# A change to a kernel

A Trainium2 kernel in raw Bass. Each change is traced through the code before it is run; then its result is given, and at the end why.

## The inputs

From the reference program:

~~~python
D_MODEL = 1024
BATCH = 1
SEQ = 1024
DEPTH = 1
N_META = 16
GRID_W = 64
HEAD_DIM = 64
N_Q_HEADS = 8
N_KV_HEADS = 2
GQA_GROUP = N_Q_HEADS // N_KV_HEADS
ATTN_WIDTH = N_Q_HEADS * HEAD_DIM
KV_WIDTH = N_KV_HEADS * HEAD_DIM
FOURIER_GROUPS = 8
FOURIER_GROUP_DIM = 64
FOURIER_WIDTH = FOURIER_GROUPS * FOURIER_GROUP_DIM
MIX_WIDTH = FOURIER_WIDTH + ATTN_WIDTH
IN_WIDTH = 2 * FOURIER_WIDTH + ATTN_WIDTH + 2 * KV_WIDTH + ATTN_WIDTH
SPLIT_POINTS = (FOURIER_WIDTH, 2 * FOURIER_WIDTH, 2 * FOURIER_WIDTH + ATTN_WIDTH,
                2 * FOURIER_WIDTH + ATTN_WIDTH + KV_WIDTH,
                2 * FOURIER_WIDTH + ATTN_WIDTH + 2 * KV_WIDTH)
Q_BLOCK = 128
ROPE_THETA = 10000.0
AXIS_ROT_DIM = HEAD_DIM // 2
AXIS_N_FREQ = AXIS_ROT_DIM // 2
EPS = 1e-6
PLE_DIM = 256
D_MIX = D_MODEL
RET_HEADS = 4
RET_HEAD_DIM = 128
RET_WIDTH = RET_HEADS * RET_HEAD_DIM
RET_CHUNK = 128
MLA_HEADS = 8
MLA_NOPE_DIM = 64
MLA_ROPE_DIM = 32
MLA_V_DIM = 64
MLA_Q_LORA = 384
def setup_inputs(seed=0):
    out = dict(first_inputs(seed))
    for name, value in second_inputs(seed + 1).items():
        if name != "x":
            out[name + "_2"] = value
    return out
def setup_inputs(seed=0):
    import zlib
    import numpy as np
    out = dict(_drawn_inputs(seed))
    spreads = {}
    factors = {'b_fmix': 3.725,
     'q_norm_g': 8.0,
     'k_norm_g': 8.0,
     'mla_q_norm_2': 7.703,
     'mla_kv_norm_2': 5.123,
     'ple_norm_2': 3.581,
     'b_ple_gate_2': 8.0,
     'ret_gn_w_2': 8.0}
    for name, (base, spread) in spreads.items():
        noise = np.random.default_rng([zlib.crc32(name.encode()), seed]).standard_normal(out[name].shape)
        drawn = base * np.exp(spread * noise) if base else spread * noise
        out[name] = __import__('jax').numpy.asarray(drawn.astype(out[name].dtype))
    for name, factor in factors.items():
        out[name] = (out[name] * factor).astype(out[name].dtype)
    return out
~~~

## The kernel

This version passes the check below. Parts that the changes do not touch are left out, as marked.

~~~python
from contextlib import ExitStack
import numpy as np
import concourse.bass as bass
from concourse import mybir
F32 = mybir.dt.float32
F32R = mybir.dt.float32r
BF16 = mybir.dt.bfloat16
I32 = mybir.dt.int32
ALU = mybir.AluOpType
ACT = mybir.ActivationFunctionType
AX = mybir.AxisListType
P = 128
# ... lines 13 to 29 left out
MQK = 96
# ... lines 31 to 52 left out
class Tok:
# ... lines 54 to 60 left out
    def value(self, loop):
        if self.loop is None:
            return self.off, 0
        n = self.loop.incs[self.q]
        if self.loop is loop:
# ... lines 66 to 76 left out
class At:
# ... lines 78 to 81 left out
    def value(self, loop):
        return self.const, (self.step if loop is not None else 0)
# ... lines 84 to 89 left out
class Program:
# ... lines 91 to 117 left out
    def emit(self, name, eng):
        q = self.q[name]
        def run(ops, loop, i):
            for op in ops:
# ... lines 122 to 127 left out
                for w in waits:
                    if w is not None:
# ... lines 130 to 135 left out
                if mark is not None:
# ... lines 137 to 140 left out
class Slot:
    def __init__(self, tok=None):
        self.free = tok
        self.outer = self.later = None
    def waits(self):
        if self.free is not None or self.later is None:
            return [self.free]
        return [self.outer, self.later]
    def enter(self):
        self.outer, self.later, self.free = self.free, Later(), None
    def leave(self):
        if self.free is None:
# ... lines 153 to 156 left out
def two_block_kernel(nc, xT, pT, pos, slabs, cols, squares, rope1, dft, wf, cd, outT):
    with ExitStack() as ctx:
# ... lines 159 to 214 left out
        COS3 = at("cos3", [P, T], F32, 132)
        SIN3 = at("sin3", [P, T], F32, 136)
# ... lines 217 to 238 left out
        QKS = [[at(f"qks{j}{n}", [P, T], F32R, (67 if j == 0 else 92) + 4 * n) for n in range(4)] for j in range(2)]
        VS2 = [at(f"vs2{j}", [P, 8, P], F32R, 83 + 4 * j) for j in range(2)]
# ... lines 241 to 244 left out
        MQ = at("mq", [P, T], F32, 188)
        MKV = at("mkv", [P, T], F32, 192)
        MT1 = at("mt1", [P, T], F32, 136)
# ... lines 248 to 261 left out
        PL = at("pl", [P, 2, T], F32R, 140)
# ... lines 263 to 269 left out
        A, B, C, Dp = range(4)
        s_q = {n: sem(f"s_{n}") for n in ("sp", "act", "pool", "pe", "dve")}
        s_raw = [sem(f"s_raw{j}") for j in range(2)]
        s_split = sem("s_split")
# ... lines 274 to 286 left out
        def copy_(o, i, *w, scale=1.0):
            return act(lambda e, k: e.activation(r(o, k), r(i, k), ACT.Copy, scale=scale), *w)
        def fun(f, o, i, *w, scale=1.0, bias=0.0, acc=None):
            if acc is None:
                return act(lambda e, k: e.activation(r(o, k), r(i, k), f, scale=scale, bias=bias), *w)
            return act(lambda e, k: e.activation(r(o, k), r(i, k), f, scale=scale, bias=bias, accum_out=acc), *w)
        def tt(o, a, b, op, *w, q="dve"):
            return do(q, lambda e, k: e.tensor_tensor(r(o, k), r(a, k), r(b, k), op), *w,
                      *(own(o, a, b) if q == "dve" else []))
        def ts(o, a, s1, op0, *w, s2=None, op1=None, q="dve"):
            if op1 is None:
# ... lines 298 to 323 left out
        MUL, ADD, SUB, MAX = ALU.mult, ALU.add, ALU.subtract, ALU.max
# ... lines 325 to 329 left out
        def slab_split(s, step):
# ... lines 331 to 336 left out
            do("pool", lambda e, k: e.tensor_tensor(WL[j][:, :], RAW[:, j, :], WH[j][:, :], SUB), h,
# ... lines 338 to 352 left out
        def project(s, step, blocks, xh, xl, outs, *w, xw=None, m=P, last=True, start=True, stop=True):
# ... lines 354 to 357 left out
            for bi, (blk, kt) in enumerate(blocks):
                wh, wl = WH[j][:, blk * P:blk * P + m], WL[j][:, blk * P:blk * P + m]
                for pas, (lw, xx) in enumerate(((wh, xh), (wh, xl), (wl, xh))):
                    for oi, (o, c0, cn) in enumerate(outs):
# ... lines 362 to 364 left out
                        if pas < 2 and oi == 0 and xw is not None:
# ... lines 366 to 373 left out
        def both(p):
            return PS[p][:, :, :].rearrange("p a b -> p (a b)")
        ps = [Slot() for _ in range(4)]
# ... lines 377 to 384 left out
        def sums(tile, pair, w, meta=None, square=None):
            sq = SQC[:, 1, :] if square is None else square
# ... lines 387 to 389 left out
            if meta is not None:
                t = mm(PS[meta][:, 0, 0:META], sq, tile[:, T:L], True, True, *ps[meta].waits())
            return t
        def rstd(rs, pair, n, *w, meta=None):
            a = fun(ACT.Sqrt, rs[:, 0:T], both(pair), *w, scale=1.0 / n, bias=col("eps"))
            if meta is not None:
# ... lines 396 to 398 left out
            return recip(rs[:, 0:L if meta is not None else T], rs[:, 0:L if meta is not None else T], a)
        def split_tile(hi, lo, src, tmp, w):
            h = copy_(hi, src, w)
            return h, tt(lo, src, hi, SUB, h)
# ... lines 403 to 411 left out
        def squares_to_psum(tiles, waits, tmp, pair, meta, width):
            n = len(tiles)
            free = [None, None]
            for j in range(n):
# ... lines 416 to 421 left out
                if meta is not None:
# ... lines 423 to 429 left out
        free = [None, None]
        for kt in range(KT):
            n_ = stt(TMP[2 + kt % 2][:, :], X[:, kt, :], col("norm_g", kt), RS[:, :], MUL, MUL, t_rs, w_cols,
                     free[kt % 2])
            xw[0][kt] = copy_(XH[:, kt, :], TMP[2 + kt % 2][:, :], n_)
            free[kt % 2] = xw[1][kt] = tt(XL[:, kt, :], TMP[2 + kt % 2][:, :], XH[:, kt, :], SUB, xw[0][kt])
# ... lines 436 to 440 left out
        pair_meta = [(A, C), (B, Dp)]
        ft_zero = dve(lambda e, k: e.memset(FT[:, :, L:L + 2], 0.0), xw[1][KT - 1])
        def f_in():
            for j in range(2):
# ... lines 445 to 447 left out
                a = vcopy(lambda k, j=j: FT[:, k * 2 + j, META:L], both(p), t)
# ... lines 449 to 451 left out
        ft_done = ps[B].free
# ... lines 453 to 457 left out
        def turn(t, p, pm, meta, g, width):
            a = copy_(raw[:, 0:T], both(p), t, *S_raw.waits())
            ps[p].free = a
            if meta:
                a = copy_(raw[:, T:L], pm, t)
# ... lines 463 to 469 left out
            v = tt(t1[:, 0:width], t1[:, 0:width], t2[:, 0:width], ADD, v)
# ... lines 471 to 479 left out
        t = project(S_IN1 + 4, 0, full, xh, xl, halves(A) + [(PS[C][:, 0, 0:META], T, META)],
                    *ps[A].waits(), *ps[C].waits(), xw=xw)
        a, b_, v_ = turn(t, A, PS[C][:, 0, 0:META], True, "k_g", L)
        ps[C].free = a
        t = project(S_IN1 + 5, 0, full, xh, xl, halves(B) + [(PS[Dp][:, 1, 0:META], T, META)],
                    *ps[B].waits(), *ps[Dp].waits())
        t_v = copy_(V1[:, 0:T], both(B), t)
        t_v = copy_(V1[:, T:L], PS[Dp][:, 1, 0:META], t)
        ps[B].free = ps[Dp].free = t_v
        t_k = norm_heads(b_, v_, C, Dp, K1[:, :], L)
        def q_tiles():
            t = project(S_IN1 + 6, 2, full, xh, xl, halves(A), *ps[A].waits())
            _, b0, v0 = turn(t, A, None, False, "q_g", T)
            t = project(S_IN1 + 7, 2, full, xh, xl, halves(B), *ps[B].waits())
            norm_heads(b0, v0, C, None, lambda k: Q1[:, k * 2, :], T)
            _, b1, v1 = turn(t, B, None, False, "q_g", T)
# ... lines 496 to 499 left out
        def gates():
            for j in range(2):
                p = (A, B)[j]
                t = project(S_IN1 + 10 + j, 2, full, xh, xl, halves(p), *ps[p].waits())
                a = fun(ACT.Tanh, TMP[j][:, 0:T], both(p), t, *S_th[j].waits(), scale=0.5)
                g = stt(lambda k, j=j: GT[:, k * 2 + j, :], TMP[j][:, 0:T], 1.0, both(p), ADD, MUL, a)
                S_th[j].free = ps[p].free = g
        loop(4, ps + S_th, gates)
        t_gates = ps[B].free
# ... lines 509 to 513 left out
        f1 = tt(FE[:, :, 0:NM], FT[:, :, 0:NM], FT[:, :, L:L - NM:-1], ADD, t_gates, ft_done, ft_zero)
        f2 = tt(FO[:, :, 0:NM], FT[:, :, 0:NM], FT[:, :, L:L - NM:-1], SUB)
        z = dve(lambda e, k: e.memset(WBD[:, :, :, :], 0.0), f1)
        for a in range(2):
            t = mm(PS[A][:, a, :], CD[:, a, :], WF[:, :], True, True, *ps[A].waits(), w_wf, w_cd)
        for a in range(2):
            for h in range(2):
                rows = slice(64 * h, 64 * h + 64)
                c = dcopy(WBD[rows, a, :, 64 * h:64 * h + 64],
                          PS[A][rows, a, :].rearrange("p (j two c) -> p j two c", two=2, c=64)[:, :, h, :], t, z)
        ps[A].free = c
        w_g = c
        for mt in range(MT5):
            w = min(P, NM - mt * P)
            p = (A, B, C, Dp)[mt % 4]
# ... lines 529 to 532 left out
            ga = copy_(GA[0:w, mt, :], PS[p][0:w, 0, :], t)
            gb = copy_(GB[0:w, mt, :], PS[p][0:w, 1, :], t)
# ... lines 535 to 537 left out
        for dt in range(4):
            for h in range(2):
                p = (A, B, C, Dp)[(MT5 + n) % 4]
# ... lines 541 to 548 left out
                q_ = copy_(QSB[:, 0:cn], PS[p][:, 1, 0:cn], t, *S_q.waits())
                k0 = META - 1 if h == 0 else 0
                k1 = cn if h == 0 else cn - 1
                x = stt(PSB[:, 0:cn], PS[p][:, 0, 0:cn], col("b_fmix", dt), QSB[:, 0:cn], ADD, SUB, q_, S_p.free)
# ... lines 553 to 555 left out
                y = stt(PSB[:, cn:2 * cn], PS[p][:, 0, 0:cn], col("b_fmix", dt), QSB[:, 0:cn], ADD, ADD)
# ... lines 557 to 561 left out
        for kv in range(2):
            mine, rest = slice(64 * kv, 64 * kv + 64), slice(64 - 64 * kv, 128 - 64 * kv)
            a = copy_(KHH[kv][mine, :], K1[mine, :], t_four, t_k)
            t_kh = copy_(KHH[kv][rest, :], K1[mine, :])
            tt(KLL[kv][mine, :], K1[mine, :], KHH[kv][mine, :], SUB, a)
            t_kl = tt(KLL[kv][rest, :], K1[mine, :], KHH[kv][mine, :], SUB)
# ... lines 568 to 571 left out
        src = [PS[C][:, :, :].rearrange("p a (k c) -> p (a k) c", c=P)[:, :, 64 * kv:64 * kv + 64] for kv in range(2)]
        srm = [PS[Dp][0:META, 0, 64 * kv:64 * kv + 64] for kv in range(2)]
        for kv in range(2):
            copy_(VS1[kv][:, 0:8, 0:64], src[kv], t, t_four)
            a = copy_(VS1[kv][0:META, 8, 0:64], srm[kv])
        for kv in range(2):
            t_vs = tt(VS1[kv][:, 0:8, 64:128], src[kv], VS1[kv][:, 0:8, 0:64], SUB, a)
            t_vs = tt(VS1[kv][0:META, 8, 64:128], srm[kv], VS1[kv][0:META, 8, 0:64], SUB)
        ps[C].free = ps[Dp].free = t_vs
# ... lines 581 to 586 left out
        S_tc = [Slot(t_vs), Slot(t_vs)]
        S_sc = [ps[A], ps[B]]
        at_slots = S_qs + S_pb + S_pm + S_pt + [S_pmh, S_sm, S_av] + S_smc + S_tc + S_ot + S_sc
        scale1 = HD ** -0.5
        st = {}
        def stage(s, tile):
            mine, rest = slice(64 * s, 64 * s + 64), slice(64 - 64 * s, 128 - 64 * s)
            a = vcopy(QST[s][mine, :], lambda k: Q1[mine, k + tile, :], *S_qs[s].waits())
            st["q", s] = tt(QST[s][rest, :], lambda k: Q1[mine, k + tile, :], QST[s][mine, :], SUB, a)
        def meta_scores(g):
# ... lines 597 to 602 left out
            S_sm.free = st["smc", g] = copy_(SMC[:, g % 2, :], PS[Dp][:, 0, 0:4 * META], t, *S_smc[g % 2].waits())
# ... lines 604 to 617 left out
        def maxima(u):
            v, g = u % 4, u // 4
            m = dve(lambda e, k: e.tensor_reduce(MXM[:, v:v + 1], both(u % 2), AX.X, MAX), *waits_of("s", u),
# ... lines 621 to 623 left out
        def exps(u):
            v, g = u % 4, (u // 4) % 2
            S_sc[u % 2].free = fun(ACT.Exp, PB[v][:, :], both(u % 2), st["nb", u], *S_pb[v].waits(), scale=scale1,
# ... lines 627 to 631 left out
        def norms(u):
            v, g = u % 4, (u // 4) % 2
            x = tt(RI[:, v:v + 1], RSA[:, v:v + 1], RSM[:, v:v + 1], ADD, st["e", u])
# ... lines 635 to 637 left out
        def turns(u):
            v = u % 4
            for h in range(2):
                for kt in range(4):
                    c = (4 * h + kt) * P
                    t = tr(PS[C][:, h, kt * P:kt * P + P], PB[v][:, c:c + P], SQC[:, 0, :],
                           *(waits_of("p", u) + S_tc[h].waits() if kt == 0 else []), mark=kt == 3)
                st["t", u, h] = t
            S_pb[v].free = t
        def parts(u):
            v, g = u % 4, (u // 4) % 2
            w = S_pt[g].waits() if v == 0 else []
            for h in range(2):
                src = PS[C][:, h, :].rearrange("p (k q) -> p k q", q=P)
                dst = slice(4 * h, 4 * h + 4)
                a = copy_(PTH[g][:, dst, v * P:v * P + P], src, st["t", u, h], *w)
                S_tc[h].free = tt(PTL[g][:, dst, v * P:v * P + P], src, PTH[g][:, dst, v * P:v * P + P],
                                  SUB, a, *w)
        def meta_parts(u):
            g = (u // 4) % 2
            for x in range(4):
                t = tr(PS[C][0:META, 0, x * P:x * P + P], PM[g][:, x, :], SQC[:, 0, :],
                       *(S_tc[0].waits() if x == 0 else []), mark=x == 3)
            S_pm[g].free = t
            a = copy_(PMH[:, :], PS[C][0:META, 0, :], t, *S_pmh.waits())
            st["l", u // 4] = S_tc[0].free = tt(PML[:, :], PS[C][0:META, 0, :], PMH[:, :], SUB, a, *S_pmh.waits())
# ... lines 664 to 674 left out
        def outputs(g, tile):
# ... lines 676 to 678 left out
            a = copy_(OT[g % 2][mine, :], PS[Dp][rest, 1, :], t, *S_ot[g % 2].waits())
            x = tt(OT[g % 2][mine, :], OT[g % 2][mine, :], PS[Dp][mine, 1, :], ADD, a)
# ... lines 681 to 738 left out
        ps[C].free, ps[Dp].free = S_tc[0].free, S_av.free
# ... lines 740 to 744 left out
        def split_all(src, w, hi=MH, lo=ML):
            xw = ([None] * KT, [None] * KT)
            for m in range(KT):
                xw[0][m] = copy_(hi[:, m, :], src[:, m, :], w)
                xw[1][m] = tt(lo[:, m, :], src[:, m, :], hi[:, m, :], SUB, xw[0][m])
# ... lines 750 to 760 left out
        for inv, sgn, CO, SI in (("inv_ret", "sgn_ret", COS2, SIN2), ("inv_mla", "sgn_mla", COS3, SIN3)):
            x = ts(ANG[:, :], PI[:, :], col(inv), MUL, w_pos, last_a)
            x = ts(KR_[:, :], ANG[:, :], 1.0 / TWO_PI, MUL, x, s2=MAGIC, op1=ADD)
            x = ts(KR_[:, :], KR_[:, :], MAGIC, SUB, x)
            for c in (C1, C2, C3):
                x = stt(RED[:, :], KR_[:, :], -c, ANG[:, :] if c == C1 else RED[:, :],
                        MUL, ADD, x)
# ... lines 768 to 775 left out
        def out1():
            for j in range(2):
                p = (A, B)[j]
                t = project(S_OUT1 + j, 2, full, mh, ml, halves(p), *ps[p].waits(), xw=xw)
                hm = lambda k, j=j: H[:, k * 2 + j, :]
                x = tt(hm, hm, both(p), ADD, t, *w_h)
                ps[p].free = x
                a = tt(N1[j][:, :], hm, hm, MUL, x)
                S_n[j].free = st["acc"] = tt(ACC1[:, :], ACC1[:, :], N1[j][:, :], ADD, a)
# ... lines 785 to 791 left out
        for m in range(KT):
# ... lines 793 to 796 left out
            else:
                y = tt(ACC1[:, :], ACC1[:, :], N1[m % 2][:, :], ADD, a)
            S_n[m % 2].free = y
        def norm_split(src, g, rs, w, tmp, slots):
            xw = ([None] * KT, [None] * KT)
            for m in range(KT):
                v = stt(tmp[m % 2][:, :], src[:, m, :], col(g, m), rs[:, :], MUL, MUL, w, slots[m % 2].free)
                xw[0][m] = copy_(MH[:, m, :], tmp[m % 2][:, :], v)
                slots[m % 2].free = xw[1][m] = tt(ML[:, m, :], tmp[m % 2][:, :], MH[:, m, :], SUB, xw[0][m])
# ... lines 806 to 816 left out
        def turn2(p, dst, slot, t, sc):
            a = copy_(RRAW[:, :], both(p), t, *S_rr.waits(), scale=sc)
# ... lines 819 to 823 left out
            y = tt(dst[:, :], dst[:, :], RT1[:, :], ADD, y)
# ... lines 825 to 828 left out
        def retention():
            t = project(s_ret, 4, full, mh, ml, halves(A), *ps[A].waits(), xw=xw)
            k_ = turn2(A, RK, S_rk, t, ret_scale)
            z_ = dcopy(TINY[:, 32:33], lambda k: COLS[:, bass.ds(k + COL["zeta"], 1)], *S_zt.waits())
            z_ = dcopy(TINY[:, 33:34], lambda k: COLS[:, bass.ds(k + COL["gch"], 1)])
            t = project(s_ret + 1, 4, full, mh, ml, halves(B), *ps[B].waits())
            v_ = copy_(RV[:, :], both(B), t, *S_rv.waits())
            ps[B].free = v_
# ... lines 837 to 839 left out
            kn = ts(RKN[:, :, :].rearrange("p a b -> p (a b)"), both(C), TINY[:, 32:33], MUL, t, z_, *S_kn.waits())
# ... lines 841 to 845 left out
            vn = copy_(RVN[:, :, :].rearrange("p a b -> p (a b)"), both(Dp), t, *S_vn.waits())
            ps[Dp].free = vn
            t = project(s_ret + 2, 4, full, mh, ml, halves(A), *ps[A].waits())
# ... lines 849 to 853 left out
            for n in range(NCH - 1):
                x = stt(chunk(RV, n + 1), chunk(RV, n), TINY[:, 33:34],
                        PS[C][:, n // 4, (n % 4) * CH:(n % 4) * CH + CH], MUL, ADD, x)
            ps[C].free = S_zt.free = x
            states = x
            q_ = turn2(A, RQ, S_rq, t, 1.0)
            t = project(s_ret + 3, 4, full, mh, ml, halves(B), *ps[B].waits())
            th = RKN[:, :, :].rearrange("p a b -> p (a b)")
            a = fun(ACT.Tanh, th, both(B), t, u, scale=0.5)
            x = stt(lambda k: GR[:, k, :], th, 1.0, both(B), ADD, MUL, a)
            S_kn.free = x
            ps[B].free = x
# ... lines 866 to 870 left out
            S_rk.free = S_rq.free = t
            sc = tt(RT1[:, :].rearrange("p (n c) -> p n c", c=CH),
                    PS[Dp][:, :, :].rearrange("p a (n c) -> p (a n) c", c=CH),
                    lambda k: RX[:, k + 4, :].unsqueeze(1).to_broadcast([P, NCH, CH]), MUL, t, q_)
            ps[Dp].free = sc
            for n in range(NCH):
                o = PS[A][:, n // 4, (n % 4) * CH:(n % 4) * CH + CH]
                mm(o, chunk(RV, n), chunk(RRAW, n), True, False, xq, states, *ps[A].waits(), mark=False)
                t = mm(o, RVN[:, n, :], chunk(RT1, n), False, True, sc, mark=n == 7)
            S_rr.free = S_t.free = S_rv.free = S_vn.free = t
            a = vcopy(lambda k: MX[:, k, :], both(A), t)
            ps[A].free = a
        loop(4, ps + ret_slots, retention)
        t_ret = ps[A].free
        split_to(S_MLA)
        S_lt = [Slot(t_ret), Slot(t_ret)]
        lora = []
        xw_mean = SQC[:, 3, :]
        y = sq_ = None
        for n in range(6):
            p = (A, B)[n % 2]
            t = project(S_LORA + n, 0, full, mh, ml, halves(p), *ps[p].waits())
            a = copy_(CQR[:, n, :] if n < 5 else KRR[:, :], both(p), t, t_ret)
            ps[p].free = a
            lora.append(a)
            if 1 <= n < 5:
                m = n - 1
                v = sums(LT[0], Dp, sq_, square=xw_mean)
                S_lt[0].free = v
                y = rstd(LT[1], Dp, 1, v, S_lt[1].free)
                y = stt(MX[:, m, :], MX[:, m, :], col("ret_gn", m), LT[1][:, :], MUL, MUL, y)
                S_lt[1].free = y
                y = stt(MX[:, m, :], MX[:, m, :], 0.5, GR[:, m, :], MUL, MUL, y)
            if n < 4:
                v = sums(MX[:, n, :], C, t_ret, square=xw_mean)
                x = tt(MX[:, n, :], MX[:, n, :], both(C), SUB, v)
                ps[C].free = x
                sq_ = fun(ACT.Square, LT[0][:, :], MX[:, n, :], x, S_lt[0].free)
        t_gn = y
        t_lora = t
        cw = ([None] * 5, [None] * 5)
        free = [S_lt[0].free, t_gn]
        for name, lo, cnt, pair, rs in (("mla_q", 0, 3, C, LP[0]), ("mla_kv", 3, 2, Dp, LP[1])):
            for j in range(cnt):
                b = j % 2
                a = fun(ACT.Square, LT[b][:, :], CQR[:, lo + j, :], free[b], t_gn)
                mm(PS[pair][:, 0, :], SQC[:, 1, :], LT[b][:, 0:HALF], j == 0, j == cnt - 1, a, *ps[pair].waits(),
                   mark=False)
                free[b] = mm(PS[pair][:, 1, :], SQC[:, 1, :], LT[b][:, HALF:T], j == 0, j == cnt - 1)
            x = rstd(rs, pair, cnt * P, free[(cnt - 1) % 2])
            for j in range(cnt):
                b = j % 2
                v = stt(LT[b][:, :], CQR[:, lo + j, :], col(name, j), rs[:, :], MUL, MUL, x, free[b])
                cw[0][lo + j] = copy_(CNH[:, lo + j, :], LT[b][:, :], v, t_lora)
                free[b] = cw[1][lo + j] = tt(CNL[:, lo + j, :], LT[b][:, :], CNH[:, lo + j, :], SUB, cw[0][lo + j])
        cn_done = free[0], free[1]
        tt(KRR[64:96, :], KRR[64:96, :], COS3[64:96, :], MUL, lora[5], t_tab)
        x = tt(LT[0][64:96, :], KRR[96:128, :], SIN3[96:128, :], MUL, *cn_done)
        x = tt(KRR[64:96, :], KRR[64:96, :], LT[0][64:96, :], ADD, x)
        for j in range(2):
            a = copy_(QKS[j][2][64:96, :], KRR[64:96, :], x, t_lora, *w_spill)
            t_kr = tt(QKS[j][3][64:96, :], KRR[64:96, :], QKS[j][2][64:96, :], SUB, a)
        cm = load("act", CMF[:, :, :], squares[4:5].rearrange("n p c -> p n c"), t_kr)
        c1 = dcopy(CMB[:, 0, :], CMF[:, 0, :], cm)
        t_cmb = dcopy(CMB[:, 1, :], SQC[:, 0, :], c1)
        def cnh(kt, c, n):
            return CNH[:, kt, c:c + n]
        def cnl(kt, c, n):
            return CNL[:, kt, c:c + n]
        S_set, S_v2 = [Slot(t_kr), Slot(t_kr)], [Slot(t_kr), Slot(t_kr)]
        ready = [Slot(), Slot()]
        S_mq, S_mkv, S_mt = Slot(t_kr), Slot(t_kr), Slot(t_kr)
        LPB = LPS + [LP[u % 3] for u in range(3, 8)]
        S_lps, S_lp = [Slot(t_kr) for _ in range(3)], [Slot(t_kr) for _ in range(3)]
        S_lpb = S_lps + [S_lp[u % 3] for u in range(3, 8)]
        S_ptl, S_mot = Slot(t_kr), Slot()
        S_av = Slot(ps[Dp].free)
        S_tc = [Slot(ps[C].free), Slot(ps[C].free)]
        ml_slots = ready + S_set + S_v2 + [S_mq, S_mkv, S_mt] + S_lps + S_lp + [S_ptl, S_mot, S_av] + S_tc + [ps[A], ps[B]]
        scale2 = MQK ** -0.5
# ... lines 951 to 981 stand in the diff
            q0 = u * P
            n = q0 + P
            for h in range((n + HALF - 1) // HALF):
                c = slice(h * HALF, min(n, h * HALF + HALF))
                o = PS[u % 2][:, h, 0:c.stop - c.start]
                diag = c.start <= q0 < c.stop
                mm(o, QH[0:MQK, q0:q0 + P], KH[0:MQK, c], True, False, *ready[j].waits(), *p.waits(), mark=False)
                mm(o, QH[0:MQK, q0:q0 + P], KL[0:MQK, c], False, False, mark=False)
                t = mm(o, QL[0:MQK, q0:q0 + P], KH[0:MQK, c], False, not diag, mark=not diag)
                if diag:
                    t = mm(PS[u % 2][:, h, q0 - c.start:q0 - c.start + P], CMB[:, 1, :], CMB[:, 0, :], False, True,
                           t_cmb)
            st["s", j, u] = t
        def maxima(j, u):
            v, n = u % 4, u * P + P
            m = dve(lambda e, k: e.tensor_reduce(MXM[:, v:v + 1], both(u % 2)[:, 0:n], AX.X, MAX),
                    *waits_of("s", j, u))
            st["nb", u] = ts(NB[:, v:v + 1], MXM[:, v:v + 1], -scale2, MUL, m)
        def exps(j, u):
            v, n = u % 4, u * P + P
            st["e", u] = ps[u % 2].free = fun(ACT.Exp, LPB[u][:, 0:n], both(u % 2)[:, 0:n], st["nb", u],
                                              *S_lpb[u].waits(), scale=scale2, bias=NB[:, v:v + 1],
                                              acc=RSA[:, v:v + 1])
        def norms(j, u):
            v, n = u % 4, u * P + P
            x = recip(RI[:, v:v + 1], RSA[:, v:v + 1], st["e", u])
            st["p", j, u] = tt(LPB[u][:, 0:n], LPB[u][:, 0:n], RI[:, v:v + 1].to_broadcast([P, n]), MUL, x,
                               q="pool")
        def turns(j, u):
            for kt in range(u + 1):
                h = kt // 4
                last = kt == u or kt % 4 == 3
                t = tr(PS[C][:, h, (kt % 4) * P:(kt % 4) * P + P], LPB[u][:, kt * P:kt * P + P], SQC[:, 0, :],
                       *(waits_of("p", j, u) + S_tc[h].waits() if kt % 4 == 0 else []), mark=last)
                st["t", u, h] = t
            S_lpb[u].free = t
        def parts(j, u):
            v = u % 4
            w = S_ptl.waits() if v == 0 else []
            for h in range((u + 4) // 4):
                k0, k1 = 4 * h, min(4 * h + 4, u + 1)
                src = PS[C][:, h, 0:(k1 - k0) * P].rearrange("p (k q) -> p k q", q=P)
                a = copy_(LTH[:, k0:k1, v * P:v * P + P], src, st["t", u, h], *w)
                S_tc[h].free = tt(LTL[:, k0:k1, v * P:v * P + P], src, LTH[:, k0:k1, v * P:v * P + P], SUB, a, *w)
                st["l", u] = S_tc[h].free
        def values(j, u):
            g = u // 4
            nk = 4 * g + 4
            for kt in range(nk):
                c0 = max(0, kt - 4 * g) * P
                for hl, Pt in enumerate((LTH, LTL)):
                    last = kt == nk - 1 and hl == 1
                    t = mm(PS[Dp][:, 1, c0:HALF], VS2[j][:, kt, :], Pt[:, kt, c0:HALF], kt == 0 and hl == 0, last,
                           st["l", u], *ready[j].waits(), *S_av.waits(), mark=last)
            S_ptl.free = st["o", u] = t
            if g == 1:
                S_v2[j].free = S_set[j].free = t
        def outputs(j, u, tile):
            g = u // 4
            mine, rest = slice(64 * j, 64 * j + 64), slice(64 - 64 * j, 128 - 64 * j)
            a = copy_(MOT[mine, :], PS[Dp][rest, 1, :], st["o", u], *S_mot.waits())
            dst = lambda k: MX[mine, k + tile, g * HALF:g * HALF + HALF]
            S_av.free = S_mot.free = tt(dst, MOT[mine, :], PS[Dp][mine, 1, :], ADD, a, t_gn)
        def step(j, u, tile, nxt=None, last=False):
            front = u < 8 or not last
            jf, f = (j, u) if u < 8 else (1 - j, u - 8)
# ... lines 1048 to 1054 stand in the diff
                maxima(jf, f)
            if b >= 0:
                parts(j, b)
            if front:
                exps(jf, f)
                norms(jf, f)
            if b >= 0 and b % 4 == 3:
                values(j, b)
                outputs(j, b, tile)
# ... lines 1064 to 1074 stand in the diff
        hand = carried(("p", 0, 0), ("p", 0, 1), ("s", 0, 2))
        def mla_pair():
            slab_split(S_MLA + 2, 2)
            for u in range(LAG, 8 + LAG):
                step(0, u, 4, (1, 2))
            slab_split(S_MLA + 3, 2)
            for u in range(LAG, 8 + LAG):
                step(1, u, 4, (2, 2))
            for key, slot in hand:
                slot.free = st[key]
        loop(3, ml_slots + [x for _, x in hand], mla_pair)
        for u in range(LAG, 8 + LAG):
            step(0, u, 7, (7, 0))
        for u in range(LAG, 8 + LAG):
            step(1, u, 7, last=True)
        done_split[0] = S_OUT2
        t_mla = S_av.free
        ps[C].free, ps[Dp].free = S_tc[1].free, S_av.free
        w_h = [load("act", H[:, m, :], hs[m], t_mla, *w_spill) for m in range(KT)]
        xw = split_all(MX, t_mla)
        z2 = dve(lambda e, k: e.memset(ACC2[:, :], 0.0), t_mla)
        S_n = [Slot(), Slot()]
        split_to(S_FFN)
        def out2():
            for j in range(2):
                p = (A, B)[j]
                t = project(S_OUT2 + j, 2, full, mh, ml, halves(p), *ps[p].waits(), xw=xw)
                b = fun(ACT.Square, N2[j][:, :], both(p), t, z2, *S_n[j].waits())
                a = vcopy(lambda k, j=j: O2[:, k * 2 + j, :], both(p), b)
                ps[p].free = a
                S_n[j].free = st["acc"] = tt(ACC2[:, :], ACC2[:, :], N2[j][:, :], ADD, b)
        loop(4, ps + S_n, out2)
        x = norm_sum(ACC2, C, RS2, D, st["acc"])
        for m in range(KT):
            b = m % 2
            v = stt(O2[:, m, :], O2[:, m, :], col("post_mix", m), RS2[:, :], MUL, MUL, x)
            v = tt(H[:, m, :], H[:, m, :], O2[:, m, :], ADD, v, w_h[m])
            a = fun(ACT.Square, N2[b][:, :], H[:, m, :], v, S_n[b].free)
            y = dcopy(ACC2[:, :], N2[b][:, :], a) if m == 0 else tt(ACC2[:, :], ACC2[:, :], N2[b][:, :], ADD, a)
            S_n[b].free = y
        x = norm_sum(ACC2, Dp, RS2, D, y)
        xw = norm_split(H, "pre_ffn", RS2, x, N2, S_n)
        z3 = dve(lambda e, k: e.memset(FA[:, :, :].rearrange("p a b -> p (a b)"), 0.0), xw[1][KT - 1])
        S_th, S_hf, S_hb = [Slot(z3), Slot(z3)], [Slot(z3), Slot(z3)], [Slot(z3), Slot(z3)]
        hb_ready = [Slot(), Slot()]
        ffn_slots = ps + S_th + S_hf + S_hb + hb_ready
        st = {}
        def gate_up(s, step, b):
            for m in range(2):
                pg, pu = (A, C)[m], (B, Dp)[m]
                t = project(s + 2 * m, step, full, mh, ml, halves(pg), *ps[pg].waits(), xw=xw)
                a = fun(ACT.Tanh, TH[m][:, :], both(pg), t, *S_th[m].waits(), scale=0.5)
                x = stt(TH[m][:, :], TH[m][:, :], 1.0, both(pg), ADD, MUL, a)
                ps[pg].free = x
                t = project(s + 2 * m + 1, step, full, mh, ml, halves(pu), *ps[pu].waits())
                x = stt(HF[m][:, :], TH[m][:, :], 0.5, both(pu), MUL, MUL, t, x, *S_hf[m].waits())
                ps[pu].free = S_th[m].free = x
                a = copy_(HBH[b][:, m, :], HF[m][:, :], x, *(S_hb[b].waits() if m == 0 else []))
                S_hf[m].free = tt(HBL[b][:, m, :], HF[m][:, :], HBH[b][:, m, :], SUB, a,
                                  *(S_hb[b].waits() if m == 0 else []))
            hb_ready[b].free = S_hf[1].free
        def down(s, step, b):
            for m in range(8):
                p = m % 4
                hx = lambda kt, c, n: HBH[b][:, kt, c:c + n]
                lx = lambda kt, c, n: HBL[b][:, kt, c:c + n]
                ws = hb_ready[b].waits() if m == 0 else []
                t = project(s + m // 4, step, [(2 * (m % 4), 0), (2 * (m % 4) + 1, 1)], hx, lx, halves(p),
                            *ps[p].waits(), *ws, last=m % 4 == 3)
                x = tt(FA[:, m, :], FA[:, m, :], both(p), ADD, t)
                ps[p].free = x
            S_hb[b].free = t
            st["fa"] = x
        split_to(S_PLEP)
        gate_up(S_FFN, 0, 0)
        def ffn_pair():
            gate_up(S_FFN + 4, 12, 1)
            down(S_FFN + 8, 12, 0)
            gate_up(S_FFN + 10, 12, 0)
            down(S_FFN + 14, 12, 1)
# ... lines 1155 to 1160 left out
        for j in range(2):
            pw[0][j] = copy_(PH[:, j, :], PR[:, j, :], w_p)
            pw[1][j] = tt(PL[:, j, :], PR[:, j, :], PH[:, j, :], SUB, pw[0][j])
        S_n = [Slot(t_ffn), Slot(t_ffn)]
        def add_square(src, b, acc, first, w):
            a = fun(ACT.Square, TH[b][:, :], src, w, S_n[b].free)
            y = dcopy(acc, TH[b][:, :], a) if first else tt(acc, acc, TH[b][:, :], ADD, a)
            S_n[b].free = y
            return y
        for m in range(8):
# ... lines 1171 to 1174 left out
            a = copy_(EB[:, m, :], both(p), t, t_ffn)
# ... lines 1176 to 1181 left out
        for m in range(KT):
            v = stt(FA[:, m, :], FA[:, m, :], col("post_ffn", m), RS3[:, :], MUL, MUL, x)
            v = tt(H[:, m, :], H[:, m, :], FA[:, m, :], ADD, v)
            hw[0][m] = copy_(GH[:, m, :], H[:, m, :], v, t_e)
            hw[1][m] = tt(GL[:, m, :], H[:, m, :], GH[:, m, :], SUB, hw[0][m], v)
# ... lines 1187 to 1189 left out
        for m in range(KT):
            p = (A, B, C, Dp)[m % 4]
            t = project(S_PLEG + m, 0, full, lambda kt, c, n: GH[:, kt, c:c + n], lambda kt, c, n: GL[:, kt, c:c + n],
                        halves(p), *ps[p].waits(), xw=hw)
            a = fun(ACT.Tanh, OB[:, m, :], both(p), t, e_done[KT - 1], hb, scale=0.5, bias=TINY[:, 40 + m:41 + m])
            ps[p].free = a
            x = stt(OB[:, m, :], OB[:, m, :], 1.0, EB[:, m, :], ADD, MUL, a, e_done[m], hb)
            x = stt(OB[:, m, :], OB[:, m, :], 0.5, H[:, m, :], MUL, ADD, x)
# ... lines 1198 to 1256 left out
def slab_layout(w_in, w_out, w_in2, w_uq, w_ukv, w_o, w_gate, w_up, w_down, w_pp, w_pg):
# ... lines 1258 to 1282 left out
    for h in range(MH_):
        q = w_uq[:, h * MQK:h * MQK + MQK]
        q = np.concatenate([q, q[:, 64 + sw]], axis=1)
        kv = w_ukv[:, h * 128:h * 128 + 128]
        x = np.concatenate([tile(q, 0), tile(kv, 0)], axis=1)
# ... lines 1288 to 1331 left out
~~~

## The check

Each version is built for the chip and then run in the instruction-level simulator with its race detector on. The run must end, and the outputs must be finite and agree with the reference within bounds. A version can fail by a data race, a semaphore race, a deadlock, NaN or inf, wrong values, a read of memory that it has not written, or a refusal by the build. The simulator fills memory that was never written with NaN and refuses most reads of bytes that still belong to an earlier tile.

## Change 1, to the kernel above

~~~diff
--- before.py
+++ after.py
@@ -951,31 +951,30 @@
         st = {}
         def mla_project(h, step, j):
             s = S_MLA + h
-            QH, QL, KH, KL = QKS[j]
             project(s, step, [(0, 0), (1, 1), (2, 2)], cnh, cnl, halves(A), *ps[A].waits(), xw=cw, last=False)
             t = project(s, step, [(3, 3), (4, 4)], cnh, cnl, halves(B), *ps[B].waits(), xw=cw)
-            a = copy_(MQ[:, :], both(A), t, *S_mq.waits())
-            ps[A].free = a
-            b = copy_(MKV[:, :], both(B), t, *S_mkv.waits())
-            ps[B].free = b
-            tt(MT1[64:96, :], MQ[96:128, :], SIN3[96:128, :], MUL, a, *S_mt.waits())
-            x = tt(MQ[64:96, :], MQ[64:96, :], COS3[64:96, :], MUL)
-            x = tt(MQ[64:96, :], MQ[64:96, :], MT1[64:96, :], ADD, x)
-            S_mt.free = x
-            kh = copy_(KH[0:64, :], MKV[0:64, :], b, *S_set[j].waits())
-            a = copy_(QH[0:MQK, :], MQ[0:MQK, :], x)
-            S_mq.free = tt(QL[0:MQK, :], MQ[0:MQK, :], QH[0:MQK, :], SUB, a, *S_set[j].waits())
-            st["kl"] = tt(KL[0:64, :], MKV[0:64, :], KH[0:64, :], SUB, kh)
-            st["kv"] = b
+            st["mq"] = ps[A].free = copy_(MQ[:, :], both(A), t, *S_mq.waits())
+            st["kv"] = ps[B].free = copy_(MKV[:, :], both(B), t, *S_mkv.waits())
+        def query_sines():
+            st["qs"] = tt(MT1[64:96, :], MQ[96:128, :], SIN3[96:128, :], MUL, st["mq"], *S_mt.waits())
+        def query_cosines():
+            st["qc"] = tt(MQ[64:96, :], MQ[64:96, :], COS3[64:96, :], MUL, st["mq"])
+        def query_turned():
+            st["mq"] = S_mt.free = tt(MQ[64:96, :], MQ[64:96, :], MT1[64:96, :], ADD, st["qs"], st["qc"])
+        def key_parts(j):
+            a = copy_(QKS[j][2][0:64, :], MKV[0:64, :], st["kv"], *S_set[j].waits())
+            st["kl"] = tt(QKS[j][3][0:64, :], MKV[0:64, :], QKS[j][2][0:64, :], SUB, a)
+            S_mkv.free = st["kl"]
+        def query_parts(j):
+            a = copy_(QKS[j][0][0:MQK, :], MQ[0:MQK, :], st["mq"], *S_set[j].waits())
+            ready[j].free = S_mq.free = tt(QKS[j][1][0:MQK, :], MQ[0:MQK, :], QKS[j][0][0:MQK, :], SUB, a, st["kl"])
         def mla_values(j):
             for kt in range(8):
                 t = tr(PS[C][:, kt // 4, (kt % 4) * P:(kt % 4) * P + P], MKV[:, kt * P:kt * P + P], SQC[:, 0, :],
                        st["kv"], *S_tc[0].waits(), *S_tc[1].waits(), mark=kt == 7)
             v = PS[C][:, :, :].rearrange("p a (k c) -> p (a k) c", c=P)[:, :, 64:128]
             a = copy_(VS2[j][:, :, 0:64], v, t, *S_v2[j].waits())
-            ready[j].free = S_tc[0].free = S_tc[1].free = tt(VS2[j][:, :, 64:128], v, VS2[j][:, :, 0:64], SUB, a,
-                                                            st["kl"])
-            S_mkv.free = ready[j].free
+            S_tc[0].free = S_tc[1].free = tt(VS2[j][:, :, 64:128], v, VS2[j][:, :, 0:64], SUB, a)
         def scores(j, u):
             QH, QL, KH, KL = QKS[j]
             p = ps[u % 2]
@@ -1048,7 +1047,7 @@
             b = u - LAG
             if b >= 0:
                 turns(j, b)
-            project_now = u == 3 and nxt is not None
+            project_now = u == 2 and nxt is not None
             if u + 1 < (8 if last else 11) and not project_now:
                 scores(jf if u + 1 != 8 else 1 - j, (u + 1) % 8)
             if front:
@@ -1064,11 +1063,23 @@
             if project_now:
                 mla_project(*nxt, 1 - j)
                 scores(j, u + 1)
+                query_sines()
+            if u == 3 and nxt is not None:
+                mla_values(1 - j)
+                query_cosines()
             if u == 4 and nxt is not None:
-                mla_values(1 - j)
+                key_parts(1 - j)
+                query_turned()
+            if u == 5 and nxt is not None:
+                query_parts(1 - j)
         split_to(S_MLA + 2)
         mla_project(0, 0, 0)
+        query_sines()
         mla_values(0)
+        query_cosines()
+        key_parts(0)
+        query_turned()
+        query_parts(0)
         scores(0, 0)
         step(0, 0, 4)
         step(0, 1, 4)
~~~

### Trace

1. The diff, hunk by hunk.
- Hunk 1: `mla_project` keeps the two `project` calls and the copies of pair A into MQ and pair B into MKV. The rotation splits into `query_sines`, `query_cosines`, `query_turned` (MQ, MT1, S_mt). The hi/lo splits become `key_parts` (`QKS[j][2..3]`, MKV, S_set, S_mkv) and `query_parts` (`QKS[j][0..1]`, S_mq, `ready[j]`). `mla_values` no longer sets `ready[j]` or `S_mkv.free`, and drops `st["kl"]`.
- Hunk 2: `project_now` moves from u == 3 to u == 2 (ps[A], ps[B], slabs).
- Hunk 3: the helpers are placed at u = 2, 3, 4, 5, and in the same order in the prologue.

2. Queue order for one step sequence on head j, building head 1-j. The diff shows `step(0, 0, 4)` and `step(0, 1, 4)` before the loop, and the loop hands over `("s", 0, 2)`. The loop therefore starts at u = 2, so LAG = 2 and u runs 2..9.
- u=2. PE: turns(j,0), projects into A and B, scores(j,3). ACT: parts, exps(2), MQ copy, MKV copy. DVE: maxima, parts, recip, query_sines.
- u=3. PE: turns(j,1), scores(j,4), 8 transposes of MKV. ACT: parts, exps(3), VS2 hi copy. DVE: maxima(3), parts, recip, VS2 lo `tt`, query_cosines.
- u=4. PE: turns(j,2), scores(j,5). ACT: ..., KH copy. DVE: ..., KL `tt`, query_turned.
- u=5. PE: values(j,3). ACT: QH copy. DVE: QL `tt`, which becomes `ready[1-j]`.
- u=7 issues `scores(1 - j, 0)`, the first reader of the new set.

3. Hunk 2, PSUM pairs at u=2. Scores of row u sit in `PS[u % 2]`. exps(2) sets `ps[0].free`, and the first project waits `ps[A].waits()`, which holds that token. `ps[B]` holds exps(1), from the previous sequence's u=9 (f=1) or from `step(0, 1, 4)`. The `not project_now` test suppresses scores(j,3) earlier in the step. It is issued after the projects into PS[1], with `p.waits()` equal to the MKV copy. scores(j,4) at u=3 goes to PS[0] and waits on the MQ copy. `slab_split(S_MLA + 2, 2)` comes before the u loop, so the slab split is still issued ahead of its project. Both pairs are handed over by tokens.

4. MQ and MT1. `query_sines` waits `st["mq"]` (the ACT copy) and `S_mt`. `query_cosines` also waits on the copy. It writes rows 64:96 while sines read rows 96:128, so the two do not overlap. `query_turned` waits on `st["qs"]` and `st["qc"]`, then rebinds `st["mq"]`. `query_parts` therefore reads the rotated rows after that add. The next MQ copy waits on `S_mq`, the QL `tt`, which itself waits on the QH copy `a`. MT1 is placed at 136, the same offset as SIN3. Both names and their row ranges are unchanged: rows 64:96 are written and rows 96:128 read. The query chain is complete.

5. `key_parts` and `query_parts` against the old readers of the set. Both copies wait `S_set[j]`, the last `values` matmul of that head at g == 1. That matmul was issued at u=9 of the previous sequence, after that head's scores on PE. The Trainium skill, TensorE page, states that matmuls start and finish in program order, so those scores are finished. The KL and QL `tt` lines wait on their copies and inherit the order. `ready[j]` waits on the QH copy and `st["kl"]`, so all four parts are in place before the scores read them. Closed by `*S_set[j].waits()`.

6. Does `values(j, u)` still see VS2 finished? `ready[j]` no longer names the VS2 lo `tt`. It names the QL `tt`, which waits on the QH copy. That copy comes later on ACT than the VS2 hi copy, and the QL `tt` comes later on DVE than the VS2 lo `tt`. A second chain uses tokens only. The VS2 lo `tt` becomes `S_tc[0].free`. turns at u=4 waits on it, and each later `parts` descends from a `turns`. `values(1-j, 3)` waits `st["l", 3]` from the next sequence, which lies downstream of that chain. For head 0 of the prologue, `turns(0,0)` at trip 0, u=2, waits on the same S_tc token. VS2 is safe for reading. For writing, its hi copy waits on `S_v2`.

7. PS[C] at u=3. The transposes wait on `S_tc[0]` (parts(j,1)) and `S_tc[1]` (parts of row 7 of the previous head, or the initial token). turns(j,2) waits on the VS2 `tt` before writing bank 0. Bank 1 is next written by turns(j,4), which waits on `S_tc[1]`, still that `tt`. No bank is shared by two engines at once.

8. The removed line `S_mkv.free = ready[j].free`. MKV has three readers: the PE transposes in `mla_values`, the ACT KH copy, and the DVE KL `tt`. The old token was the VS2 `tt`, which waited on `a` (and through it on the transposes `t`) and on `st["kl"]`. The new token is `st["kl"]`, whose only listed wait is the KH copy. Can the next `copy_(MKV[:, :], both(B), t, *S_mkv.waits())` overwrite MKV while transposes still read it?
- That copy also waits on `t`, the next head's project on PE. The project is issued at u=2 of the following sequence, after the transposes of u=3.
- The TensorE page says a transpose is a matmul with the data as one operand. Matmuls finish in order, so `t` complete means the transposes are complete. The page warns that a weight load can be pulled ahead, which only makes the read earlier.
- A token chain exists as well. The transposes lead to the VS2 hi copy, then the VS2 `tt`, then turns(j,2) through `S_tc[0]`, and that PE instruction comes before the later project.
- In the prologue: transposes of head 0, then `mla_project(1, ...)` at trip 0, u=2, where turns(0,0) waits on the VS2 `tt` just before the project.
The KH copy is covered because `st["kl"]` waits on it. The write-after-read on MKV is ordered.

9. Tokens across the loop edge. Every `st` key of the helpers is set and used within u = 2..5 of one sequence. `ready`, `S_set`, `S_v2`, `S_mq`, `S_mkv`, `S_mt` and `S_tc` are all in `ml_slots`, and each is set in the body. On trip 0, `S_set[1]` is `t_kr`. On trips 1 and 2 it is the carried values token. After the loop, `step(0, u, 7, (7, 0))` builds head 7, and the last sequence has `nxt` None. `ready[1-j]` is set at u=5, before the u=7 read. How `Later` resolves is in lines that are left out.

10. Deadlock. Each added instruction waits only on tokens issued earlier in program text or on the previous trip, so the queues cannot form a cycle. No operand or buffer is new, so legality and space stay as they were.

11. Weighing. No fault was found. The riskiest change is the weaker `S_mkv` token before the MKV overwrite. It is closed by the wait on `t` in that same copy, backed by the `S_tc[0]` chain through `turns`. Next is VS2 readiness, closed by `st["l", u]` and `ready[j]`. The remaining risk is a data race report if the detector counts these chains differently. The version is expected to pass.

Verdict before the run: it passes the check (chance of passing: 85 in 100).

### Result

The version passed the check.

## Why change 1 passed

A near version failed with a data race:

~~~text
RaceCondition: Serialization hazard (Pool instruction with Q7 core 6 reading SBUF partitions 96-111 then Pool instruction with Q7 core 0 reading SBUF partitions 96-111): the earlier instruction is Pool instruction #234 and engine Pool is only synchronized with Pool instructions through #233 when the current instruction issues; two Q7 cores both reading, or both writing, the same 16 SBUF partitions at the same time can corrupt data and hang the Pool engine (seen on trn2 hardware). Make the Pool engine wait for the earlier instruction's completion before it issues the current one.
Earlier instruction:
[cut]
~~~

From that version to this one:

~~~diff
--- before.py
+++ after.py
@@ -957,9 +957,9 @@
             st["kv"] = ps[B].free = copy_(MKV[:, :], both(B), t, *S_mkv.waits())
         def query_sines():
-            st["qs"] = tt(MT1[64:96, :], MQ[96:128, :], SIN3[96:128, :], MUL, st["mq"], *S_mt.waits(), q="pool")
+            st["qs"] = tt(MT1[64:96, :], MQ[96:128, :], SIN3[96:128, :], MUL, st["mq"], *S_mt.waits())
         def query_cosines():
-            st["qc"] = tt(MQ[64:96, :], MQ[64:96, :], COS3[64:96, :], MUL, st["mq"], q="pool")
+            st["qc"] = tt(MQ[64:96, :], MQ[64:96, :], COS3[64:96, :], MUL, st["mq"])
         def query_turned():
-            st["mq"] = S_mt.free = tt(MQ[64:96, :], MQ[64:96, :], MT1[64:96, :], ADD, st["qs"], st["qc"], q="pool")
+            st["mq"] = S_mt.free = tt(MQ[64:96, :], MQ[64:96, :], MT1[64:96, :], ADD, st["qs"], st["qc"])
         def key_parts(j):
             a = copy_(QKS[j][2][0:64, :], MKV[0:64, :], st["kv"], *S_set[j].waits())
~~~

The version holds because the three rotation helpers leave `tt` at its default `q="dve"`. Each waits on its producer: `st["mq"]`, then `st["qs"]` and `st["qc"]`. The printed ops left on Pool have operands that start at partition 0: the `q="pool"` multiply in `norms` and the subtract in `slab_split`.

The near version added `q="pool"` to all three helpers. The deciding rule comes from the message: two Q7 cores must not both read the same 16 partitions unless Pool waits for the earlier instruction. Cores are counted from the operand's start partition.

Core 0 on partitions 96-111 means an operand that starts at 96, which matches `MQ[96:128, :]` and `SIN3[96:128, :]` in `query_sines`. Core 6 on partitions 96-111 (6 × 16 = 96) means an operand that starts at 0. The message is cut, so #234 is likely a slab subtract from `split_to(S_MLA + 2)`, or else the `norms` multiply. The listed waits, `st["mq"]` and `S_mt`, did not cover #234: Pool was synchronized only through #233. With every printed Pool operand starting at 0, the printed Pool ops of the passing code give each partition group to the same core every time.

The other weak place is `S_mkv.free = st["kl"]`. The MKV copy also waits on `t`, a later matmul, and the Trainium skill, "TensorE: Matmul & The Clock Gate", states that matmuls finish in program order. Chip: not run.

The trace in hindsight. One detail of step 7 is false: for head 0 on trip 0, `S_tc[1]` at u=3 holds the VS2 `tt` of the prologue's `mla_values(0)`, not the initial token. The order that the step argues for still holds. Step 8 closed the change that the trace ranked riskiest: the weaker `S_mkv` token is covered by the wait on `t` and by the `S_tc[0]` chain through `turns`. Step 2 placed the rotation ops on DVE, which is the property the near version lost, though the trace drew nothing from that.

Step 2 inferred LAG = 2, since its definition is left out. Step 3 rested on the partly unprinted `slab_split`, and step 9 on the unprinted `Later`. The first argument of step 6 used the wait on `ready[j]` with queue order, and its token chain carried the point as well.

The pass settles the doubt in step 11: the detector accepts these chains. It settles nothing about the chip.

To carry over. When elementwise ops are split out or moved between engines, check which queue each one lands on. For a Pool op whose operand starts at a different partition than earlier Pool ops, count the cores from that start, and look for a wait on the earlier Pool instruction that touches the same 16 partitions.
